# A change to a kernel

A Trainium2 kernel in Tile. Each change is traced through the code before it is run; then its result is given, and at the end why.

## The inputs

From the reference program:

~~~python
D_MODEL = 1024
BATCH = 1
SEQ = 512
DEPTH = 2
DEC_BATCH = 8
DEC_SEQ = 1
PAST_LEN = 1024
PAGE_SIZE = 128
N_A = DEPTH // 2
N_B = DEPTH - N_A
MEM_TOKENS = 256
MEM_HEADS = 4
MEM_W = D_MODEL // 4
MEM_HD = MEM_W // MEM_HEADS
MIX_MAIN = D_MODEL - MEM_W
RET_HEADS = 6
RET_HD = MIX_MAIN // RET_HEADS
RET_CHUNK = 128
SWA_HEADS = 12
SWA_KV_HEADS = 4
SWA_HD = MIX_MAIN // SWA_HEADS
WINDOW = 128
D_FF = 4 * D_MODEL
EPS = 1e-6
kernel_name = 'yoco_retention_swa_sink_memory_decoder'
F32 = jnp.float32
_drawn_inputs = setup_inputs
def setup_inputs(seed: int = 0) -> dict:
    key = jax.random.key(seed)
    ks = jax.random.split(key, 24)
    nrm = lambda k, shape, s: s * jax.random.normal(k, shape, jnp.float32)
    gain = lambda k, shape: 1.0 + 0.02 * jax.random.normal(k, shape, jnp.float32)
    return {
        'x_prompt': nrm(ks[0], (BATCH, SEQ, D_MODEL), 1.0),
        'x_sample': nrm(ks[1], (DEC_BATCH, DEC_SEQ, D_MODEL), 1.0),
        'cache_mem_k': nrm(ks[2], (DEPTH, DEC_BATCH, MEM_TOKENS, MEM_HEADS, MEM_HD), 1.0),
        'cache_mem_v': nrm(ks[3], (DEPTH, DEC_BATCH, MEM_TOKENS, MEM_HEADS, MEM_HD), 1.0),
        'state_ret': nrm(ks[4], (N_A, DEC_BATCH, RET_HEADS, RET_HD, RET_HD), 0.3),
        'cache_swa_k': nrm(ks[5], (DEC_BATCH, WINDOW, SWA_KV_HEADS, SWA_HD), 1.0),
        'cache_swa_v': nrm(ks[6], (DEC_BATCH, WINDOW, SWA_KV_HEADS, SWA_HD), 1.0),
        'mem_prompt': nrm(ks[7], (BATCH, MEM_TOKENS, D_MODEL), 1.0),
        'norm_mix': gain(ks[8], (DEPTH, D_MODEL)),
        'w_in_a': nrm(ks[9], (N_A, D_MODEL, 4 * MIX_MAIN + MEM_W), D_MODEL ** -0.5),
        'w_out_a': nrm(ks[10], (N_A, MIX_MAIN + MEM_W, D_MODEL), (MIX_MAIN + MEM_W) ** -0.5),
        'w_in_b': nrm(ks[11], (N_B, D_MODEL, MIX_MAIN + MEM_W), D_MODEL ** -0.5),
        'w_out_b': nrm(ks[12], (N_B, MIX_MAIN + MEM_W, D_MODEL), (MIX_MAIN + MEM_W) ** -0.5),
        'attn_sinks': nrm(ks[13], (N_B, SWA_HEADS), 1.0),
        'norm_mem': gain(ks[14], (DEPTH, D_MODEL)),
        'w_mem_kv': nrm(ks[15], (DEPTH, D_MODEL, 2 * MEM_W), D_MODEL ** -0.5),
        'norm_kv': gain(ks[16], (D_MODEL,)),
        'w_kv': nrm(ks[17], (D_MODEL, 2 * SWA_KV_HEADS * SWA_HD), D_MODEL ** -0.5),
        'norm_mlp': gain(ks[18], (DEPTH, D_MODEL)),
        'w_up': nrm(ks[19], (DEPTH, D_MODEL, D_FF), D_MODEL ** -0.5),
        'w_down': nrm(ks[20], (DEPTH, D_FF, D_MODEL), D_FF ** -0.5),
        'norm_final': gain(ks[21], (D_MODEL,)),
    }
def setup_inputs(seed=0):
    import zlib
    import numpy as np
    out = dict(_drawn_inputs(seed))
    spreads = {}
    factors = {'attn_sinks': 2.854, 'norm_mem': 2.773, 'norm_kv': 7.772, 'norm_final': 7.513}
    for name, (base, spread) in spreads.items():
        noise = np.random.default_rng([zlib.crc32(name.encode()), seed]).standard_normal(out[name].shape)
        drawn = base * np.exp(spread * noise) if base else spread * noise
        out[name] = jnp.asarray(drawn.astype(out[name].dtype))
    for name, factor in factors.items():
        out[name] = (out[name] * factor).astype(out[name].dtype)
    return out
~~~

## The kernel

This version passes the check below. Parts that the changes do not touch are left out, as marked.

~~~python
import itertools
import math
from contextlib import ExitStack, contextmanager
from functools import partial
import numpy as np
import concourse.bacc as bacc
import concourse.bass as bass
import concourse.tile as tile
from concourse import mybir
from concourse.bass_utils import run_bass_kernel_spmd
F32 = mybir.dt.float32
F32R = mybir.dt.float32r
I32 = mybir.dt.int32
AF = mybir.ActivationFunctionType
ALU = mybir.AluOpType
AX = mybir.AxisListType
P = 128
D = 1024
KT = D // P
T = 512
NB = 8
TT = T + NB
HALVES = (slice(0, T // 2), slice(T // 2, TT))
EVEN = TT // 2
MEM = 256
RH = 6
NCH = T // P
SH = 12
FFG = 4
FK = 8
UK = KT // 2
EPS = 1e-6
NEG = -1e30
DK = P ** -0.5
SCALE = 64 ** -0.5
RS = -8192.0
ROLE_7 = ('mm', 'mm', 'ws')
BUFS_F = dict(blk=2, u=5, t=5, ws=2)
ROLE_D = ('wt', 'ot')
ORDER_F = "uddudduddudd"
ENG_UL = "vvvvvvvv"
ENG_T = "vvvp"
ENG_L = "vvpppvp"
ENG_R = dict(a='ppppvppv', m='pppppppv', f='pppppppv', b='vvvvvpvv', y='vppppppv')
ENG_B = "pvvvvvvv"
ENG_W = "pvppppvp"
BUFS_W = dict(wr=3, wh=3, wl=3)
BUFS_A = dict(blk=2, qkv=6, wp=2, mp=4, wpT=3, qw=1, kvs=1, ld=5)
BANKS = dict(mm=3, ws=2, wt=2, ot=1)
ORDER_A = "mhhhmhhhshkkhshkhshshkkkakhaakghhaghhhggghg"
ROLE_W = "mm"
BUFS_B = dict(blk=2, wp=3, mp=4, wpT=6, ld=5)
TAIL_P = (3, 5, 7)
STORES = ((1, 3, 5, 7), (0, 2, 4, 7))
KEEP = 4
POOL_W = (1, 4, 5)
POOL_N = (0, 1)
ORDER_B = "kasakkskasqqsaqwqwqwwqWwWWwWooSSSoSowWWowoWWoo"
def alibi_slopes(n):
    def pow2(m):
        start = 2.0 ** (-8.0 / m)
        return [start ** (i + 1) for i in range(m)]
    if math.log2(n).is_integer():
        s = pow2(n)
    else:
        c = 2 ** int(math.floor(math.log2(n)))
        s = pow2(c) + pow2(2 * c)[0::2][: n - c]
    return np.asarray(s, np.float32)
SLOPES = alibi_slopes(SH)
LOG_G = np.log1p(-(2.0 ** (-5.0 - np.arange(RH)))).astype(np.float32)
G1 = [float(x) for x in np.exp(LOG_G)]
GC = [float(x) for x in np.exp(np.float32(P) * LOG_G)]
def head_of(blk, half):
    return 6 * (blk // 3) + 3 * half + blk % 3
GAINS = ("mix0", "mix1", "mem0", "mem1", "kv", "mlp0", "mlp1", "final")
def constants():
    idx = np.arange(P, dtype=np.float32)
    diff = idx[None, :] - idx[:, None]
    dec = np.where(diff >= 0, np.exp(np.maximum(diff, 0)[None] * LOG_G[:, None, None]), 0.0)
    wq = np.exp((idx + 1.0)[None, :] * LOG_G[:, None])
    dist = idx[:, None] + P - np.arange(2 * P, dtype=np.float32)[None, :]
    sb = np.zeros((P, P + 1), np.float32)
    msk = np.zeros((P, 2, P), np.float32)
    for j in range(4):
        for h in range(SH):
            sb[32 * j + h] = -SLOPES[h] * (P - np.arange(P + 1, dtype=np.float32))
    for b in range(NB):
        msk[b, b // 4, 32 * (b % 4):32 * (b % 4) + 32] = 1.0
    groups = {
        "c": {"ident": np.eye(P), "ones": np.ones((P, 1))},
        "ca": {"decay": (dec * DK).transpose(1, 0, 2), "wq": np.broadcast_to(wq[None], (P, RH, P)),
               "wk": np.exp((P - 1.0 - idx)[:, None] * LOG_G[None, :]) * DK},
        "cb": {"nd": np.where((dist >= 0) & (dist <= P), -dist, NEG), "sbias": sb, "msk": msk},
    }
    return {g: {n: np.ascontiguousarray(a, np.float32).reshape(P, -1) for n, a in c.items()} for g, c in groups.items()}
CONSTS = constants()
def build(tc, d, o):
    nc = tc.nc
    with ExitStack() as ctx:
        pool = lambda name, bufs, **kw: ctx.enter_context(tc.tile_pool(name=name, bufs=bufs, **kw))
        cp = pool("cp", 1)
        wp = pool("wp", 1)
        hp = pool("hp", 11)
# ... lines 104 to 109 left out
        def phase(name, **tags):
            with tc.tile_pool(name=name, bufs=1) as w:
                now["w"], now["tags"] = w, tags
                yield
        def ps(name, role):
            return pp.tile([P, 512], F32, name=name, tag=role, bufs=banks[role])
        def half(name, dt=F32, shape=None):
            return hp.tile(shape or [P, 4, TT], dt, name=name, tag="half")
        def blk(name, shape=None, tag="blk", dt=F32):
            return now["w"].tile(shape or [P, TT], dt, name=name, tag=tag, bufs=now["tags"][tag])
        def ld(name, shape):
            return blk(name, shape, "ld")
        def engine(choice, i, turn=0):
            return nc.gpsimd if choice[len(choice) // 2 * (turn % 2) + i] == "p" else nc.vector
        def small(name, shape, tag=None):
            return sp.tile(shape, F32, name=name, tag=tag or name)
        f = lambda ap: ap.bitcast(F32)
        v2 = lambda ap: ap.rearrange("p (a b) -> p a b", a=2)
        class Pair:
            def __init__(self, name):
                self.name, self.t = name, {}
            def _at(self, part, kt):
                k = part, kt // 4
                if k not in self.t:
                    self.t[k] = half(f"{self.name}{part}{kt // 4}", F32R)
                return self.t[k][:, kt % 4, :]
            def hi(self, kt, sl=slice(0, TT), rows=slice(0, P)):
                return self._at("h", kt)[rows, sl]
            def lo(self, kt, sl=slice(0, TT), rows=slice(0, P)):
                return self._at("l", kt)[rows, sl]
            def put(self, kt, src, sl=slice(0, TT), rows=slice(0, P), eng=nc.vector):
                nc.scalar.copy(out=self.hi(kt, sl, rows), in_=src)
                eng.tensor_sub(out=self.lo(kt, sl, rows), in0=src, in1=f(self.hi(kt, sl, rows)))
        gains = cp.tile([P, len(GAINS), KT], F32, name="gains")
        sinks = cp.tile([P, SH + 1], F32, name="sinks")
        xs = cp.tile([P, KT, TT], F32, name="xs")
        x = [xs[:, kt, :] for kt in range(KT)]
        nc.sync.dma_start(out=gains, in_=d["gains"])
        def const(group, get):
            n = sum(a.shape[1] for a in CONSTS[group].values())
            t = get([P, n], F32, name=group)
            nc.sync.dma_start(out=t, in_=d[group])
            out, i = [], 0
            for a in CONSTS[group].values():
                out.append(t[:, i:i + a.shape[1]])
                i += a.shape[1]
            return out
        ident, ones = const("c", cp.tile)
        def gain(name, kt):
            return gains[:, GAINS.index(name), kt:kt + 1]
        def chunk(src, n, name, place=None, eng=nc.vector, by=None):
            raw = wp.tile([P, n], F32, name=f"{name}r", tag="wr", bufs=BUFS_W["wr"])
            wh, wl = place or (wp.tile([P, n], F32R, name=f"{name}{i}", tag=f"w{i}", bufs=BUFS_W[f"w{i}"]) for i in "hl")
            def fill(s=slice(0, n)):
                nc.sync.dma_start(out=raw[:, s], in_=src[:, s])
                if by:
                    w = raw.rearrange("p (k c) -> p k c", k=KT)
                    nc.gpsimd.tensor_tensor(out=w, in0=w, in1=gains[:, GAINS.index(by), :].unsqueeze(2).to_broadcast([P, KT, n // KT]),
                                            op=ALU.mult)
                nc.scalar.copy(out=wh[:, s], in_=raw[:, s])
                eng.tensor_sub(out=wl[:, s], in0=raw[:, s], in1=f(wh[:, s]))
            return (wh, wl), fill
        def weights(*args, **kw):
            w, fill = chunk(*args, **kw)
            fill()
            return w
        def part(name, s, role="mm"):
            return ps(f"{name}{s}", role)[:, :HALVES[s].stop - HALVES[s].start]
        def product(t, w, act, b, s, order, nb, k):
            wh, wl = w
            for kt in order:
                ws = slice((b * len(k) + kt) * P, (b * len(k) + kt + 1) * P)
                for m, (w, a) in enumerate(((wh, act.hi), (wh, act.lo), (wl, act.hi))):
                    nc.tensor.matmul(t, w[:, ws], a(kt, HALVES[s]), start=kt == k[0] and m == 0, stop=kt == k[-1] and m == 2)
        def project(src, act, name, order=range(KT), nb=1, by=None):
            w = weights(src, len(order) * nb * P, name, by=by)
            for b in range(nb):
                for s, ts in enumerate(HALVES):
                    t = part(f"{name}{b}", s)
                    product(t, w, act, b, s, order, nb, order)
                    yield b, ts, t
        def split(a, kt, g):
            nc.scalar.mul(out=a.hi(kt), in_=x[kt], mul=gain(g, kt))
            nc.vector.scalar_tensor_tensor(
                out=a.lo(kt), in0=x[kt], scalar=gain(g, kt), in1=f(a.hi(kt)), op0=ALU.mult, op1=ALU.subtract)
        def cut(op, j, src, eng):
            h, l = op[:, 0, j, :], op[:, 1, j, :]
            nc.scalar.copy(out=h, in_=src)
            eng.tensor_sub(out=l, in0=src, in1=f(h))
        def operands(name, g, scale):
            op, first = {}, {}
            left, right = slice(0, EVEN), slice(EVEN, TT)
            def combine(i, j, x0, x1, alu):
                t = blk(f"{name}t{i}{j}", [P, EVEN], "t")
                engine(ENG_T, (5, 7, 6, 4).index(i)).tensor_tensor(out=t, in0=x0, in1=x1, op=alu)
                put(i, j, t)
                return t
            def put(i, j, src):
                if i not in op:
                    op[i] = half(f"{name}{i}", F32R, [P, 2, UK, EVEN])
                cut(op[i], j, src, engine(ENG_L, i - 1))
            for kt in range(KT):
                j = kt % UK
                y = blk(f"{name}xg{kt}", tag="u")
                nc.vector.scalar_tensor_tensor(out=y, in0=x[kt], scalar=gain(g, kt), in1=scale, op0=ALU.mult, op1=ALU.mult)
                if kt < UK:
                    first[j] = y
                    put(1, j, y[:, left])
                    combine(5, j, y[:, right], y[:, left], ALU.subtract)
                else:
                    b11, b12, b21, b22 = first[j][:, left], first[j][:, right], y[:, left], y[:, right]
                    t = combine(7, j, b22, b12, ALU.subtract)
# ... lines 222 to 226 left out
        def times(t, w, op, more=False):
            nj = op.shape[2]
            for j in range(nj):
                c = slice(j * P, j * P + P)
                for m, (i, a) in enumerate(((0, 0), (0, 1), (1, 0))):
                    nc.tensor.matmul(t, w[i][:, c], op[:, a, j, :], start=not more and j == 0 and m == 0,
                                     stop=j == nj - 1 and m == 2, skip_group_check=more)
        def seven(src, op, u, name, turn):
            n = UK * P
            raw = [wp.tile([P, KT * P], F32, name=f"{name}r{i}", tag="wr", bufs=BUFS_W["wr"]) for i in range(2)]
# ... lines 237 to 240 left out
            def parts(ids, t):
                h, l = (wp.tile([P, KT * P], F32R, name=f"{name}{i}{ids[0]}", tag=f"w{i}", bufs=BUFS_W[f"w{i}"]) for i in "hl")
                c = slice(0, len(ids) * n)
                nc.scalar.copy(out=h[:, c], in_=t)
                engine(ENG_UL, (1, 5, 3, 4).index(ids[0]), turn).tensor_sub(out=l[:, c], in0=t, in1=f(h[:, c]))
                for i, k in enumerate(ids):
                    ws[k] = h[:, i * n:i * n + n], l[:, i * n:i * n + n]
            def total(i, x0, x1, alu):
                engine(ENG_W, i, turn).tensor_tensor(out=s[i], in0=x0, in1=x1, op=alu)
# ... lines 250 to 292 left out
        class Rms:
            def __init__(self, n, cw, name, tag, direct=False):
                self.n, self.cw, self.name, self.tag, self.direct = n, cw, name, tag, direct
                self.sums = [blk(f"{name}acc", [P, n], tag)]
            def add(self, kt, src):
                acc = self.sums[0]
                sq = acc if kt == 0 else blk(f"{self.name}sq{kt}", [P, self.n], self.tag)
                nc.scalar.square(out=sq, in_=src)
                if kt == KT - 1 and self.direct:
                    self.sums.append(sq)
                elif kt:
                    engine(ENG_R[self.name[0]], 0 if self.direct else kt).tensor_add(out=acc, in0=acc, in1=sq)
            def finish(self, before=None):
# ... lines 306 to 319 left out
                r = rp.tile([P, n], F32, name=f"{name}r", tag="rms")
# ... lines 321 to 323 left out
                    t = ps(f"{name}mt{i}", "wt")
# ... lines 325 to 329 left out
        def rms(name, tag="blk"):
            m = Rms(TT, TT // 5, name, tag)
            for kt in range(KT):
                m.add(kt, x[kt])
            return m
        def evac(out, ts, t, r, scale=1.0):
            nc.vector.scalar_tensor_tensor(out=out[:, ts], in0=t, scalar=scale, in1=r[:, ts], op0=ALU.mult, op1=ALU.mult)
        def normed(m, jobs):
            y, r = m.finish()
            for out, scale in jobs:
                nc.vector.scalar_tensor_tensor(out=out, in0=out, scalar=scale, in1=r, op0=ALU.mult, op1=ALU.mult)
            now["norm"] = y, r
            return r
        def first(m, jobs, scale=1.0, by=None):
            for src, act, name, out in jobs:
                for _, ts, t in project(src, act, name, by=by):
                    nc.scalar.copy(out=out[:, ts], in_=t)
            return normed(m, [(j[-1], scale) for j in jobs])
        def residual(mb, ts, t):
            nc.vector.tensor_add(out=x[mb][:, ts], in0=t, in1=x[mb][:, ts])
        memkv, memx, ca, cb = {}, {}, {}, {}
        def mem_load():
            t = half("memx", shape=[P, KT, MEM])
            nc.sync.dma_start(out=t, in_=d["memT"])
            memx["x"] = [t[:, kt, :] for kt in range(KT)]
        def mem_rms():
            m = Rms(MEM, P, "mem", "qkv")
            for kt in range(KT):
                m.add(kt, memx["x"][kt])
            rt, r = m.finish()
            memx["rt"] = now["w"].tile([P, 2], F32, name="mem_rt")
            memx["r"] = now["w"].tile([P, MEM], F32, name="mem_r")
            nc.vector.tensor_scalar(out=memx["rt"], in0=rt, scalar1=1.0 / RS, scalar2=None, op0=ALU.mult)
            nc.vector.tensor_copy(out=memx["r"], in_=r)
        def mem_kv(l):
# ... lines 365 to 374 left out
            kT = keep.tile([P, 2, MEM], F32, name=f"memk{l}")
            v = keep.tile([P, 2, MEM], F32, name=f"memv{l}")
# ... lines 377 to 400 left out
        def side_by_side(*pairs):
            last = None
            for pair in pairs:
                for m in reversed(pair):
                    i = m()
                    if last is not None:
                        tc.add_manual_dep(i.ins, last.ins.name, mybir.DependencyInfo(
                            mybir.DependencyClass.NoSync, mybir.DependencyReason.DATA), reason="side by side")
                    last = i
        def mem_attention(l, qm, out):
            kT, v = memkv[l]
            rows = [slice(0, 64), slice(64, P)]
            for bl in range(2):
                p = {}
                for qp in range(2):
                    s = [ps(f"ms{l}{bl}{hh}{qp}", "ws").rearrange("p (b m) -> p b m", b=2) for hh in range(2)]
                    side_by_side(*([partial(nc.tensor.matmul, s[hh][:, b, :], qm[bl][r, (2 * qp + b) * P:(2 * qp + b + 1) * P], kT[r, bl, :],
                                            start=True, stop=True) for hh, r in enumerate(rows)] for b in range(2)))
                    for hh in range(2):
                        t = p[hh, qp] = blk(f"p{l}{bl}{hh}{qp}", [P, 2, MEM], "mp")
                        nm, sm, ri = (small(n, [P, 2]) for n in ("nm", "sm", "ri"))
                        nc.vector.tensor_reduce(out=nm, in_=s[hh], axis=AX.X, op=ALU.max, negate=True)
                        for b in range(2):
                            nc.scalar.activation(out=t[:, b, :], in_=s[hh][:, b, :], func=AF.Exp,
                                                 bias=nm[:, b:b + 1], accum_out=sm[:, b:b + 1])
                        nc.vector.reciprocal(out=ri, in_=sm)
                        for b in range(2):
                            nc.vector.tensor_scalar(out=t[:, b, :], in0=t[:, b, :], scalar1=ri[:, b:b + 1], scalar2=None, op0=ALU.mult)
                yield
                pv = ps(f"mo{l}{bl}", "ot")
                for mh in range(2):
                    pT = []
                    for hh in range(2):
                        t = ps(f"mt{l}{bl}{hh}{mh}", "wt")
                        for qb in range(NCH):
                            nc.tensor.transpose(t[:, qb * P:qb * P + P], p[hh, qb // 2][:, qb % 2, mh * P:mh * P + P], ident)
                        pT.append(blk(f"mpT{l}{bl}{hh}{mh}", [P, T], "wpT"))
                        (nc.scalar.copy if hh else nc.vector.tensor_copy)(out=pT[hh], in_=t)
                    side_by_side([partial(nc.tensor.matmul, pv[r, :], v[:, mh, (2 * bl + hh) * 64:(2 * bl + hh) * 64 + 64], pT[hh],
                                          start=mh == 0, stop=mh == 1) for hh, r in enumerate(rows)])
                out.put(6 + bl, pv, slice(0, T))
                yield
        def mem_sample(l, qm, out):
            qdm = now["w"].tile([P, 2, NB, 32], F32, name="qdm")
            nc.gpsimd.memset(qdm, 0.0)
            for bl in range(2):
                for hh in range(2):
                    r = slice(64 * hh, 64 * hh + 64)
                    nc.vector.tensor_copy(out=qdm[r, bl, :, 2 * bl + hh], in_=qm[bl][r, T:TT])
            for g in range(2):
                s = ps(f"ss{l}{g}", "ws")[:, 0:MEM]
                for j in range(4):
                    kc = ld(f"kc{l}{g}{j}", [P, 2, MEM])
                    nc.sync.dma_start(out=kc, in_=d["mem_k"][l, :, 4 * g + j])
                    for bl in range(2):
                        nc.tensor.matmul(s[32 * j:32 * j + 32, :], qdm[:, bl, 4 * g + j, :], kc[:, bl, :],
                                         start=bl == 0, stop=bl == 1, tile_position=(0, 32 * j))
                p = blk(f"sp{l}{g}", [P, MEM], "wp")
                nm, sm, ri = (small(n, [P, 1]) for n in ("snm", "ssm", "sri"))
                nc.vector.tensor_reduce(out=nm, in_=s, axis=AX.X, op=ALU.max, negate=True)
                nc.scalar.activation(out=p, in_=s, func=AF.Exp, bias=nm, accum_out=sm)
                nc.vector.reciprocal(out=ri, in_=sm)
                nc.vector.tensor_scalar(out=p, in0=p, scalar1=ri, scalar2=None, op0=ALU.mult)
                yield
                t = ps(f"st{l}{g}", "wt")[:, 0:MEM]
                for mh in range(2):
                    nc.tensor.transpose(t[:, mh * P:mh * P + P], p[:, mh * P:mh * P + P], ident)
                pT = blk(f"spT{l}{g}", [P, 2, P], "wpT")
                nc.vector.tensor_copy(out=pT.rearrange("p a b -> p (a b)"), in_=t)
                ov = ps(f"sv{l}{g}", "ot")[:, 0:MEM]
                for j in range(4):
                    vc = ld(f"vc{l}{g}{j}", [P, 2, MEM])
                    nc.sync.dma_start(out=vc, in_=d["mem_v"][l, :, 4 * g + j])
                    for mh in range(2):
                        nc.tensor.matmul(ov[32 * j:32 * j + 32, :], pT[:, mh, 32 * j:32 * j + 32], vc[:, mh, :],
                                         start=mh == 0, stop=mh == 1, tile_position=(0, 32 * j))
                osb = blk(f"so{l}{g}", [P, MEM], "wp")
                nc.scalar.copy(out=osb, in_=ov)
                tv = ps(f"sx{l}{g}", "wt")[:, 0:MEM].rearrange("p (l j c) -> p l j c", l=2, j=4)
                for bl in range(2):
                    nc.tensor.transpose(tv[:, bl], osb[:, bl * P:bl * P + P], ident)
                res = small("mres", [P, 2, 4])
                for bl in range(2):
                    for hh in range(2):
                        r = slice(64 * hh, 64 * hh + 64)
                        nc.vector.tensor_copy(out=res[r, bl, :], in_=tv[r, bl, :, 2 * bl + hh])
                for bl in range(2):
                    out.put(6 + bl, res[:, bl, :], slice(T + 4 * g, T + 4 * g + 4))
                yield
        def retention(h, q, k, v, out):
            fl = lambda a: a.rearrange("p a b -> p (a b)")
            tok = [blk(f"{s}tok{h}", [P, NCH, P], "wp") for s in "kv"]
            for i, src in enumerate((k, v)):
                t = ps(f"rt{h}{i}", "wt")
                for n in range(NCH):
                    nc.tensor.transpose(t[:, n * P:n * P + P], src[:, n * P:n * P + P], ident)
                if i == 0:
                    nc.scalar.mul(out=fl(tok[0]), in_=t, mul=ca["wk"][:, h:h + 1])
                else:
                    nc.scalar.copy(out=fl(tok[1]), in_=t)
            ktok, vtok = tok
            qw = blk(f"qw{h}", [P, NCH - 1, P], "qw")
            nc.gpsimd.tensor_mul(out=qw, in0=q[:, P:T].rearrange("p (n q) -> p n q", q=P),
                                 in1=ca["wq"][:, h:h + 1, :].to_broadcast([P, NCH - 1, P]))
            t = ps(f"rs{h}", "ws")
            for n in range(NCH):
                cs = slice(n * P, n * P + P)
                nc.tensor.matmul(t[:, cs], k[:, cs], q[:, cs], start=True, stop=True)
            st = blk(f"sc{h}", [P, NCH, P], "wpT")
            nc.vector.tensor_mul(out=st, in0=t.rearrange("p (n q) -> p n q", n=NCH),
                                 in1=ca["decay"][:, h:h + 1, :].to_broadcast([P, NCH, P]))
            t = ps(f"rk{h}", "ws")
            for n in range(NCH):
                nc.tensor.matmul(t[:, n * P:n * P + P], ktok[:, n, :], vtok[:, n, :], start=True, stop=True)
            S = blk(f"S{h}", [P, NCH, P], "wpT")
            nc.vector.tensor_copy(out=S[:, 0, :], in_=t[:, 0:P])
            for n in range(1, NCH):
                nc.vector.scalar_tensor_tensor(out=S[:, n, :], in0=S[:, n - 1, :], scalar=GC[h],
                                               in1=t[:, n * P:n * P + P], op0=ALU.mult, op1=ALU.add)
            nc.gpsimd.dma_start(out=o["ret_p"][:, h, :], in_=S[:, NCH - 1, :])
            s0 = []
            ks = small("ks", [P, NB])
            nc.vector.tensor_scalar(out=ks, in0=k[:, T:TT], scalar1=DK, scalar2=None, op0=ALU.mult)
            for g in range(2):
                t = ps(f"rb{h}{g}", "wt").rearrange("p (b e) -> p b e", e=P)
                gs = slice(4 * g, 4 * g + 4)
                s0.append(ld(f"s0{h}{g}", [P, 4, P]))
                nc.sync.dma_start(out=s0[g], in_=d["S0"][:, h, gs])
                for j in range(4):
                    b = T + 4 * g + j
                    nc.tensor.transpose(t[:, j, :], v[:, b:b + 1].to_broadcast([P, P]), ident)
                kv = blk(f"kvs{h}{g}", [P, 4, P], "kvs")
                nc.vector.tensor_tensor(out=kv, in0=t, in1=ks[:, gs].unsqueeze(2).to_broadcast([P, 4, P]), op=ALU.mult)
                nc.vector.scalar_tensor_tensor(out=s0[g], in0=s0[g], scalar=G1[h], in1=kv, op0=ALU.mult, op1=ALU.add)
                nc.gpsimd.dma_start(out=o["ret_s"][:, h, gs], in_=s0[g])
            NG = NCH + 2
            to, ts = ps(f"ro{h}", "ot"), ps(f"rp{h}", "ws")
            for n in range(NCH):
                nc.tensor.matmul(to[:, n * P:n * P + P], st[:, n, :], vtok[:, n, :], start=True, stop=n == 0)
                if n:
                    nc.tensor.matmul(to[:, n * P:n * P + P], qw[:, n - 1, :], S[:, n - 1, :], start=False, stop=True)
            for b in range(NB):
                j, g = b % 4, b // 4
                nc.tensor.matmul(ts[32 * j:32 * j + 32, g * P:g * P + P], q[:, T + b:T + b + 1].to_broadcast([P, 32]),
                                 s0[g][:, j, :], start=True, stop=True, tile_position=(0, 32 * j))
            sl = lambda n: to[:, n * P:n * P + P] if n < NCH else ts[:, (n - NCH) * P:(n - NCH) * P + P]
            bs = small("bs", [P, NG, 6])
            mv = small("mv", [P, NG, 2])
# ... lines 549 to 551 left out
            a, y = (small(f"gn{i}", [P, NG]) for i in "ay")
            nc.vector.tensor_scalar(out=a, in0=mv[:, :, 1], scalar1=EPS, scalar2=None, op0=ALU.add)
            rsqrt(y, a)
            nc.vector.tensor_scalar(out=y, in0=y, scalar1=1.0 / RS, scalar2=None, op0=ALU.mult)
            on = blk(f"on{h}", [P, NCH, P], "wp"), blk(f"op{h}", [P, 2, P], "kvs")
            for n in range(NG):
                nc.vector.tensor_scalar(out=on[n // NCH][:, n % NCH, :], in0=sl(n), scalar1=mv[:, n, 0:1], scalar2=y[:, n:n + 1],
                                        op0=ALU.subtract, op1=ALU.mult)
            tx, ty = ps(f"rx{h}", "wt"), ps(f"ry{h}", "wt")
            for n in range(NG):
                nc.tensor.transpose((tx if n < NCH else ty)[:, (n % NCH) * P:(n % NCH) * P + P], on[n // NCH][:, n % NCH, :], ident)
            nc.scalar.copy(out=out[:, 0:T], in_=tx)
            nc.vector.tensor_copy(out=out[:, T:TT].rearrange("p (g j) -> p g j", g=2),
                                  in_=ty[:, 0:2 * P].rearrange("p (g j c) -> p g j c", g=2, j=4)[:, :, :, 0])
        def win_pair(kb, q, kT, vt, out, role):
            rows = [slice(0, 64), slice(64, P)]
            for qb in range(NCH):
                qs = slice(qb * P, qb * P + P)
                k0 = 0 if qb else P
                ks = slice((qb - 1) * P + k0, qb * P + P)
                kbs = range(k0 // P, 2)
                ot = ps(f"wo{kb}{qb}", "ot")
                s = [[ps(f"ws{kb}{qb}{hh}{i}", role if i else "ws").rearrange("p (b m) -> p b m", b=2) for i in range(2)]
                     for hh in range(2)]
                sv = [[s[hh][i // 2][:, i % 2, k0:] for i in range(3)] for hh in range(2)]
                side_by_side(*([partial(nc.tensor.matmul, sv[hh][i], q[3 * kb + i][r, qs], kT[r, ks], start=True, stop=True)
                                for hh, r in enumerate(rows)] for i in range(3)))
                p = blk(f"wp{kb}{qb}", [P, 6, 2 * P], "wp")
                pv = p[:, :, k0:]
                for j in range(6):
                    nc.vector.scalar_tensor_tensor(out=pv[:, j, :], in0=cb["nd"][:, k0:], scalar=float(SLOPES[6 * kb + j]),
                                                   in1=sv[j // 3][j % 3], op0=ALU.mult, op1=ALU.add)
                m, nm, sm, es = (small(f"w{i}", [P, 6]) for i in ("m", "nm", "sm", "es"))
                sk = sinks[:, 6 * kb:6 * kb + 6]
                nc.vector.tensor_reduce(out=m, in_=pv, axis=AX.X, op=ALU.max)
                nc.vector.tensor_max(out=m, in0=m, in1=sk)
                nc.vector.tensor_scalar(out=nm, in0=m, scalar1=-1.0, scalar2=None, op0=ALU.mult)
                nc.vector.tensor_sub(out=es, in0=sk, in1=m)
                nc.scalar.activation(out=es, in_=es, func=AF.Exp)
                for j in range(6):
                    nc.scalar.activation(out=pv[:, j, :], in_=pv[:, j, :], func=AF.Exp, bias=nm[:, j:j + 1],
                                         accum_out=sm[:, j:j + 1])
                nc.vector.tensor_add(out=sm, in0=sm, in1=es)
                nc.vector.reciprocal(out=sm, in_=sm)
                for j in range(6):
                    (nc.gpsimd if j % 3 in POOL_N else nc.vector).tensor_scalar(
                        out=pv[:, j, :], in0=pv[:, j, :], scalar1=sm[:, j:j + 1], scalar2=1.0, op0=ALU.mult, op1=ALU.mult)
                yield
                for kk in kbs:
                    pT = []
                    for hh in range(2):
                        t = ps(f"wt{kb}{qb}{hh}{kk}", "wt")
                        for i in range(3):
                            nc.tensor.transpose(t[:, i * P:i * P + P], p[:, 3 * hh + i, kk * P:kk * P + P], ident)
                        pT.append(blk(f"wpT{kb}{qb}{hh}{kk}", [P, 3 * P], "wpT"))
                        nc.scalar.copy(out=pT[hh], in_=t[:, 0:3 * P])
                    side_by_side([partial(nc.tensor.matmul, ot[r, 0:3 * P], vt[:, qb - 1 + kk, (2 * kb + hh) * 64:(2 * kb + hh) * 64 + 64],
                                          pT[hh], start=kk == k0 // P, stop=kk == 1) for hh, r in enumerate(rows)])
                for i in range(3):
                    out.put(3 * kb + i, ot[:, i * P:i * P + P], qs)
                yield
        def win_sample(q, kT, vs, out):
            for i in range(6):
                for hh in range(2):
                    r = slice(64 * hh, 64 * hh + 64)
                    nc.vector.tensor_copy(out=cb["qdw"][r, i // 3, :, head_of(i, hh)], in_=q[i][r, T:TT])
            tn = ps("wsn", "wt")[0:NB, 0:MEM]
            for i in range(2):
                nc.tensor.transpose(tn[:, i * P:i * P + P], vs[:, i, :], ident)
            vn = small("wvn", [NB, MEM])
            nc.vector.tensor_copy(out=vn, in_=tn)
            nc.gpsimd.dma_start(out=o["swa_vs"][P - 1], in_=vn)
            for g in range(2):
                s = ps(f"wss{g}", "ws")[:, 0:P + 1]
                for j2 in range(2):
                    b0 = 4 * g + 2 * j2
                    kc = ld(f"kwc{g}{j2}", [P, 2, 2, P + 1])
                    nc.sync.dma_start(out=kc[:, :, :, 0:P], in_=d["swa_k"][:, :, b0:b0 + 2])
                    for kb in range(2):
                        nc.vector.tensor_copy(out=kc[:, kb, :, P], in_=kT[kb][:, T + b0:T + b0 + 2])
                    nc.gpsimd.dma_start(out=o["swa_ks"][:, :, b0:b0 + 2], in_=kc[:, :, :, 1:P + 1])
                    for j in range(2 * j2, 2 * j2 + 2):
                        for kb in range(2):
                            nc.tensor.matmul(s[32 * j:32 * j + 32, :], cb["qdw"][:, kb, 4 * g + j, :], kc[:, kb, j % 2, :],
                                             start=kb == 0, stop=kb == 1, tile_position=(0, 32 * j))
                p = blk(f"wsp{g}", [P, P + 1], "wp")
                nc.vector.tensor_add(out=p, in0=s, in1=cb["sbias"])
                m, nm, sm, es = (small(f"ws{i}", [P, 1]) for i in ("m", "nm", "sm", "es"))
                sk = sinks[:, SH:SH + 1]
                nc.vector.tensor_reduce(out=m, in_=p, axis=AX.X, op=ALU.max)
                nc.vector.tensor_max(out=m, in0=m, in1=sk)
                nc.vector.tensor_scalar(out=nm, in0=m, scalar1=-1.0, scalar2=None, op0=ALU.mult)
                nc.scalar.activation(out=es, in_=nm, func=AF.Exp, bias=sk)
                nc.scalar.activation(out=p, in_=p, func=AF.Exp, bias=nm, accum_out=sm)
                nc.vector.tensor_add(out=sm, in0=sm, in1=es)
                nc.vector.reciprocal(out=sm, in_=sm)
                nc.vector.tensor_scalar(out=p, in0=p, scalar1=sm, scalar2=None, op0=ALU.mult)
                yield
                t = ps(f"wst{g}", "wt")
                nc.tensor.transpose(t[:, 0:P], p[:, 0:P], ident)
                nc.tensor.transpose(t[0:NB, P:2 * P], p[:, P:P + 1].to_broadcast([P, NB]), ident)
                pT = blk(f"wspT{g}", [P, P], "wpT")
                nc.scalar.copy(out=pT, in_=t[:, 0:P])
                pn = small("wpn", [NB, P])
                nc.vector.tensor_mul(out=pn, in0=t[0:NB, P:2 * P], in1=cb["msk"][0:NB, g, :])
                ov = ps(f"wso{g}", "ot")[:, 0:MEM]
                nc.tensor.matmul(ov, pn, vn, start=True, stop=False, skip_group_check=True)
                for j in range(4):
                    if j % 2 == 0:
                        b0 = 4 * g + j
                        vc = ld(f"vwc{b0}", [P, 2, MEM])
                        nc.sync.dma_start(out=vc, in_=d["swa_v"][:, b0:b0 + 2])
                        nc.gpsimd.dma_start(out=o["swa_vs"][0:P - 1, b0:b0 + 2], in_=vc[1:P])
                    nc.tensor.matmul(ov[32 * j:32 * j + 32, :], pT[:, 32 * j:32 * j + 32], vc[:, j % 2, :],
                                     start=False, stop=j == 3, tile_position=(0, 32 * j), skip_group_check=True)
                osb = blk(f"wsosb{g}", [P, MEM], "wp")
                nc.scalar.copy(out=osb, in_=ov)
                tv = ps(f"wsx{g}", "wt")[:, 0:MEM].rearrange("p (l j c) -> p l j c", l=2, j=4)
                for kb in range(2):
                    nc.tensor.transpose(tv[:, kb], osb[:, kb * P:kb * P + P], ident)
                res = small("wres", [P, 6, 4])
                for i in range(6):
# ... lines 674 to 679 left out
        def mlp(l, last):
# ... lines 681 to 684 left out
            def up(g, hid):
                for n in range(0, FK, 2):
                    u = [blk(f"u{l}{g}{n}{i}", tag="u") for i in range(2)]
                    seven([d["w_up"][l, g * FK + n + i] for i in range(2)], op, u, f"u{l}{g}{n}", n // 2)
                    if not r:
                        r.append(m.finish(before)[1])
                    for i in range(2):
                        nc.vector.scalar_tensor_tensor(out=u[i], in0=u[i], scalar=0.0, in1=r[0], op0=ALU.max, op1=ALU.mult)
                        nc.scalar.square(out=u[i], in_=u[i])
                        hid.put(n + i, u[i])
                    yield
            def down(g, hid):
                for mb in range(KT):
                    w = weights(d["w_down"][l, g, mb], FK * P, f"d{l}{g}{mb}")
                    for s, ts in enumerate(HALVES):
                        t = part(f"d{l}{g}{mb}", s, ROLE_D[s])
                        product(t, w, hid, 0, s, range(FK), 1, range(FK))
                        residual(mb, ts, t)
                    yield
            def down_last(g, hid):
# ... lines 705 to 709 left out
                for s, ts in enumerate(HALVES):
                    n = ts.stop - ts.start
                    m = Rms(n, n // 4, f"y{s}", "t", s == 1)
                    for mb in range(KT):
# ... lines 714 to 716 left out
                        m.add(mb, x[mb][:, ts])
                        nc.scalar.mul(out=x[mb][:, ts], in_=x[mb][:, ts], mul=gain("final", mb))
                        next(norm, None)
                    norm = final(m, s, ts)
                for _ in norm:
                    pass
            high = now["w"].tile([P, 4, 4, TT], F32R, name=f"hid{l}")
            def room(g):
                hid = Pair(f"hid{l}{g}")
                if g % 2:
                    hid.t.update({(part, i): high[:, 2 * j + i] for j, part in enumerate("hl") for i in range(2)})
                return hid
# ... lines 729 to 731 left out
            for g in range(1, FFG):
                run(ORDER_F, u=up(g, hids[g]), d=down(g - 1, hids[g - 1]))
            if last:
                down_last(FFG - 1, hids[FFG - 1])
            else:
                for _ in down(FFG - 1, hids[FFG - 1]):
                    pass
        def run(order, **work):
            for w in order:
                next(work[w], None)
            for w in work.values():
                for _ in w:
                    pass
        def layer_a():
            idle = blk("idle", [P, 512], "qkv").bitcast(mybir.dt.bfloat16)[:, 0:512]
            nc.vector.memset(idle, 0.0)
            t = ps("idle", "ot")
            for _ in range(10):
                nc.tensor.matmul(t, idle[:, 0:P], idle, start=True, stop=True)
# ... lines 751 to 756 left out
            chunks = [chunk(d["w_in_a"][i], D, f"qm{i}") for i in range(2)]
            acc = {(i, s): part(f"qm{i}", s, "ws" if i and s else "mm") for i in range(2) for s in range(2)}
            for kt in range(KT):
                if kt % 2 == 0:
# ... lines 761 to 764 left out
                for (i, s), t in acc.items():
                    product(t, chunks[i][0], a, 0, s, [kt], 1, range(KT))
            m = Rms(TT, TT // 5, "a", "qkv")
            for kt in range(KT):
                m.add(kt, x[kt])
            for (i, s), t in acc.items():
                nc.scalar.copy(out=qm[i][:, HALVES[s]], in_=t)
            r = normed(m, [(q, SCALE) for q in qm])
            decay, wq, ca["wk"] = const("ca", now["w"].tile)
# ... lines 774 to 776 left out
            def heads():
                for h in range(RH):
                    qkv = [blk(f"{s}{h}", tag="qkv") for s in "qkv"]
                    for i in range(3):
                        for _, ts, t in project(d["w_in_a"][2 + 3 * h + i], a, f"qkv{h}{i}"):
                            evac(qkv[i], ts, t, r)
                        if i < 2:
                            yield
                    retention(h, *qkv, oret[h])
                    yield
            def gate(h):
                gt = blk(f"gt{h}")
                for _, ts, t in project(d["w_in_a"][20 + h], a, f"ga{h}"):
                    evac(gt, ts, t, r, 0.5)
                th = blk(f"th{h}")
                nc.scalar.activation(out=th, in_=gt, func=AF.Tanh)
                nc.vector.scalar_tensor_tensor(out=gt, in0=th, scalar=1.0, in1=gt, op0=ALU.add, op1=ALU.mult)
                nc.vector.tensor_mul(out=gt, in0=gt, in1=oret[h])
                out.put(h, gt)
            def memory():
                mem_load()
                yield
                mem_rms()
                yield
            run(ORDER_A, h=heads(), g=(gate(h) for h in range(RH)), m=memory(), k=(step for l in range(2) for step in mem_kv(l)),
                s=mem_sample(0, qm, out), a=mem_attention(0, qm, out))
            for mb in range(KT):
                for _, ts, t in project(d["w_out_a"][mb], out, f"oa{mb}", [6, 7, 0, 1, 2, 3, 4, 5]):
                    residual(mb, ts, t)
        def layer_b():
            b = Pair("b")
            for kt in range(KT):
                b.put(kt, x[kt], eng=engine(ENG_B, kt))
            m = rms("b", "wp")
            r = None
            sb = now["w"].tile
            cb["qdw"] = sb([P, 2, NB, 32], F32, name="qdw")
            nc.gpsimd.memset(cb["qdw"], 0.0)
            cb["nd"], cb["sbias"], msk = const("cb", sb)
            cb["msk"] = msk.rearrange("p (g q) -> p g q", g=2)
            qb_ = [half(f"qb{i}") for i in range(2)]
            q = [qb_[i // 4][:, i % 4, :] for i in range(8)]
            qm = q[6:8]
            kvb = half("kvb", shape=[P, 4 * TT])
            kT = [kvb[:, i * TT:(i + 1) * TT] for i in range(2)]
            vt = kvb[:, 2 * TT:2 * TT + NCH * MEM].rearrange("p (n e) -> p n e", n=NCH)
            vT = [blk(f"vT{i}") for i in range(2)]
            vs = small("vs", [P, 2, NB])
            out = Pair("ob")
            def project_kv(i):
                for _, ts, t in project(d["w_kv"][i], b, f"kv{i}", by="kv"):
                    evac((kT + vT)[i], ts, t, r)
                if i == 1:
                    nc.gpsimd.dma_start(out=o["swa_kp"],
                                        in_=kvb[:, 0:2 * TT].rearrange("p (i t) -> p i t", i=2)[:, :, T - P:T])
                if i == 3:
                    for n in range(2):
                        t = ps(f"vtokp{n}", "wt")
                        for m in range(2):
                            for i in range(2):
                                nc.tensor.transpose(t[:, m * MEM + i * P:m * MEM + i * P + P],
                                                    vT[i][:, (2 * n + m) * P:(2 * n + m + 1) * P], ident)
                        nc.scalar.copy(out=vt[:, 2 * n:2 * n + 2, :].rearrange("p b e -> p (b e)"), in_=t)
                    nc.gpsimd.dma_start(out=o["swa_vp"], in_=vt[:, NCH - 1, :])
                    for i in range(2):
                        nc.vector.tensor_copy(out=vs[:, i, :], in_=vT[i][:, T:TT])
            def project_q(i):
                for _, ts, t in project(d["w_in_b"][i], b, f"qb{i}", by="mix1"):
                    evac(q[i], ts, t, r, SCALE)
            r = first(m, [(d["w_in_b"][6 + i], b, f"qb{6 + i}", qm[i]) for i in range(2)], SCALE, "mix1")
            src = lambda mb: (d["w_out_b"][mb], KT * P, f"ob{mb}")
            order = [6, 7, 0, 1, 2, 3, 4, 5]
            ahead = []
            def project_out(mb, s):
                if s == 0:
                    t = half(f"obw{mb}", F32R, [P, 2, KT * P]) if mb < KEEP else None
                    ahead.append(weights(*src(mb), t if t is None else [t[:, 0], t[:, 1]], nc.gpsimd if mb in POOL_W else nc.vector))
                t = part(f"ob{mb}", s)
                product(t, ahead[mb], out, 0, s, order, 1, order)
                residual(mb, HALVES[s], t)
            run(ORDER_B, k=(project_kv(i) for i in range(4)), q=(project_q(i) for i in range(6)),
                w=win_pair(0, q, kT[0], vt, out, ROLE_W), W=win_pair(1, q, kT[1], vt, out, ROLE_W),
                s=mem_sample(1, qm, out), S=win_sample(q, kT, vs, out), a=mem_attention(1, qm, out),
                o=(project_out(mb, 0) for mb in range(KEEP + 3)))
            for mb in range(KEEP + 3):
                project_out(mb, 1)
            for mb in range(KEEP + 3, KT):
                for _, ts, t in project(d["w_out_b"][mb], out, f"ob{mb}", order):
                    residual(mb, ts, t)
        def final(m, s, ts):
            r = m.finish()[1]
            for kt in range(KT):
                y = x[kt][:, ts]
                (nc.vector if s and kt not in TAIL_P else nc.gpsimd).tensor_mul(out=y, in0=y, in1=r)
                if kt in STORES[s]:
                    k = slice(max((i for i in STORES[s] if i < kt), default=-1) + 1, kt + 1)
                    nc.sync.dma_start(out=o["yT"][:, k, ts], in_=xs[:, k, ts])
                yield
        with phase("A", **BUFS_A):
            layer_a()
        with phase("FA", **BUFS_F):
            mlp(0, False)
        with phase("B", **BUFS_B):
            layer_b()
        with phase("FB", **BUFS_F):
            mlp(1, True)
OUTS = {
    "yT": (P, KT, TT), "ret_p": (P, RH, P), "ret_s": (P, RH, NB, P), "swa_kp": (P, 2, P), "swa_vp": (P, MEM),
    "swa_ks": (P, 2, NB, P), "swa_vs": (P, NB, MEM), "mem_k": (2, P, 2, MEM), "mem_v": (2, P, 2, MEM),
}
def _fm(a):
    return a.T.reshape(-1, P, a.shape[0]).transpose(1, 0, 2)
def _tiles(w, n=P):
    k, m = w.shape
    return w.reshape(k // P, P, m // n, n).transpose(2, 1, 0, 3).reshape(m // n, P, -1)
def kernel(**inputs):
    i = {k: np.asarray(v) for k, v in inputs.items()}
    heads = [head_of(b, s) for b in range(6) for s in range(2)]
    cols = np.concatenate([np.arange(64 * h, 64 * h + 64) for h in heads] + [np.arange(768, 1024)])
    blocks_a = [24, 25] + [j * 6 + h for h in range(RH) for j in range(3)] + list(range(18, 24))
    g = {"mix0": i["norm_mix"][0], "mix1": i["norm_mix"][1], "mem0": i["norm_mem"][0], "mem1": i["norm_mem"][1],
         "kv": i["norm_kv"], "mlp0": i["norm_mlp"][0], "mlp1": i["norm_mlp"][1], "final": i["norm_final"]}
    sinks = np.zeros((P, SH + 1), np.float32)
    sinks[:, :SH] = i["attn_sinks"][0][None]
    for j in range(4):
        sinks[32 * j:32 * j + SH, SH] = i["attn_sinks"][0]
# ... lines 903 to 925 left out
    for n, a in arrays.items():
        feed[f"in_{n}"] = np.ascontiguousarray(a)
        d[n] = nc.dram_tensor(f"in_{n}", a.shape, F32, kind="ExternalInput").ap()
    for n, s in OUTS.items():
        o[n] = nc.dram_tensor(f"out_{n}", s, F32, kind="ExternalOutput").ap()
# ... lines 931 to 933 left out
    z = {n: np.asarray(res[f"out_{n}"]) for n in OUTS}
    y = z["yT"].transpose(2, 1, 0).reshape(TT, D)
    return (
        np.ascontiguousarray(y[:T]).reshape(1, T, D),
# ... lines 938 to 948 left out
~~~

## The check

Each version is built for the chip and then run in the instruction-level simulator with its race detector on. The run must end, and the outputs must be finite and agree with the reference within bounds. A version can fail by a data race, a semaphore race, a deadlock, NaN or inf, wrong values, a read of memory that it has not written, or a refusal by the build. The simulator fills memory that was never written with NaN and refuses most reads of bytes that still belong to an earlier tile. Tile gives a tile its slot at its first write; tiles of one tag take their slots in the order in which the code first writes them, while other ready work may be reordered; a deadlock over slots is found when the kernel is built.

## Change 1, to the kernel above

~~~diff
--- before.py
+++ after.py
@@ -54,8 +54,8 @@
 STORES = ((1, 3, 5, 7), (0, 2, 4, 7))
 KEEP = 4
 POOL_W = (1, 4, 5)
-POOL_N = (0, 1)
-ORDER_B = "kasakkskasqqsaqwqwqwwqWwWWwWooSSSoSowWWowoWWoo"
+ACT_N = (2, 5)
+ORDER_B = "kaksqaqsqwakwswkwaqwswqwqWwWSWoSWoSWoSWoWoWoo"
 def alibi_slopes(n):
     def pow2(m):
         start = 2.0 ** (-8.0 / m)
@@ -594,8 +594,10 @@
                 nc.vector.tensor_add(out=sm, in0=sm, in1=es)
                 nc.vector.reciprocal(out=sm, in_=sm)
                 for j in range(6):
-                    (nc.gpsimd if j % 3 in POOL_N else nc.vector).tensor_scalar(
-                        out=pv[:, j, :], in0=pv[:, j, :], scalar1=sm[:, j:j + 1], scalar2=1.0, op0=ALU.mult, op1=ALU.mult)
+                    if j in ACT_N:
+                        nc.scalar.mul(out=pv[:, j, :], in_=pv[:, j, :], mul=sm[:, j:j + 1])
+                    else:
+                        nc.vector.tensor_scalar(out=pv[:, j, :], in0=pv[:, j, :], scalar1=sm[:, j:j + 1], scalar2=None, op0=ALU.mult)
                 yield
                 for kk in kbs:
                     pT = []
@@ -824,22 +826,21 @@
             vs = small("vs", [P, 2, NB])
             out = Pair("ob")
             def project_kv(i):
+                dst = kT[i] if i < 2 else vT[i - 2]
                 for _, ts, t in project(d["w_kv"][i], b, f"kv{i}", by="kv"):
-                    evac((kT + vT)[i], ts, t, r)
+                    evac(dst, ts, t, r)
                 if i == 1:
                     nc.gpsimd.dma_start(out=o["swa_kp"],
                                         in_=kvb[:, 0:2 * TT].rearrange("p (i t) -> p i t", i=2)[:, :, T - P:T])
+                if i > 1:
+                    t = ps(f"vtokp{i}", "wt")
+                    for n in range(NCH):
+                        nc.tensor.transpose(t[:, n * P:n * P + P], dst[:, n * P:n * P + P], ident)
+                    e = (i - 2) * P
+                    nc.scalar.copy(out=vt[:, :, e:e + P], in_=t.rearrange("p (n e) -> p n e", n=NCH))
+                    nc.vector.tensor_copy(out=vs[:, i - 2, :], in_=dst[:, T:TT])
                 if i == 3:
-                    for n in range(2):
-                        t = ps(f"vtokp{n}", "wt")
-                        for m in range(2):
-                            for i in range(2):
-                                nc.tensor.transpose(t[:, m * MEM + i * P:m * MEM + i * P + P],
-                                                    vT[i][:, (2 * n + m) * P:(2 * n + m + 1) * P], ident)
-                        nc.scalar.copy(out=vt[:, 2 * n:2 * n + 2, :].rearrange("p b e -> p (b e)"), in_=t)
                     nc.gpsimd.dma_start(out=o["swa_vp"], in_=vt[:, NCH - 1, :])
-                    for i in range(2):
-                        nc.vector.tensor_copy(out=vs[:, i, :], in_=vT[i][:, T:TT])
             def project_q(i):
                 for _, ts, t in project(d["w_in_b"][i], b, f"qb{i}", by="mix1"):
                     evac(q[i], ts, t, r, SCALE)
@@ -854,7 +855,7 @@
                 t = part(f"ob{mb}", s)
                 product(t, ahead[mb], out, 0, s, order, 1, order)
                 residual(mb, HALVES[s], t)
-            run(ORDER_B, k=(project_kv(i) for i in range(4)), q=(project_q(i) for i in range(6)),
+            run(ORDER_B, k=(project_kv(i) for i in (0, 2, 1, 3)), q=(project_q(i) for i in range(6)),
                 w=win_pair(0, q, kT[0], vt, out, ROLE_W), W=win_pair(1, q, kT[1], vt, out, ROLE_W),
                 s=mem_sample(1, qm, out), S=win_sample(q, kT, vs, out), a=mem_attention(1, qm, out),
                 o=(project_out(mb, 0) for mb in range(KEEP + 3)))
~~~

### Trace

1. The diff in order.
 - Constants: `POOL_N` goes and `ACT_N = (2, 5)` arrives. `ORDER_B` becomes `"kaksqaqsqwakwswkwaqwswqwqWwWSWoSWoSWoSWoWoWoo"`.
 - `win_pair`: the row scaling of `pv[:, j, :]` by `sm[:, j:j + 1]` (tag `wp`, SBUF) moves to ScalarE for j = 2, 5 and to VectorE for the rest.
 - `project_kv`: `dst` names the target. The transposes into `vt` are done per value block through one `wt` bank, and `vs` is filled per block.
 - `run`: the k jobs go in order 0, 2, 1, 3.

2. The softmax scaling. `nc.scalar.mul(..., mul=sm[:, j:j + 1])` has an SBUF input, an SBUF output and a [P, 1] fp32 scalar. The same form appears in `nc.scalar.mul(out=fl(tok[0]), in_=t, mul=ca["wk"][:, h:h + 1])`, and the Trainium skill's ScalarE page gives scale as an immediate or a per-partition pointer. `sm` is written by `reciprocal` on VectorE before the ScalarE read, and Tile sets that cross-engine wait. All six j are covered once. No printed line still uses `POOL_N`. Legal.

3. The value transposes. For i = 2, `dst = vT[0]`, which is `(kT + vT)[2]`; i = 3 gives `vT[1]`. Trips n = 0, 1, 2, 3 write `t[:, 0:128]`, `[128:256]`, `[256:384]`, `[384:512]`, so 512 fp32 = 2048 bytes fill one bank. The copy goes to `vt[:, :, e:e + P]` with e = 0 or 128, shape [P, 4, 128], and `t.rearrange("p (n e) -> p n e", n=NCH)` has the same shape. Old layout: block i of token tile n went to `vt[:, n, i*128:...]`. Identical content. `vs[:, i - 2, :]` matches too.

4. Does kv order 0, 2, 1, 3 export anything early? At i = 1, `swa_kp` reads kT[0] and kT[1]; kv0 ran first and kv1 has just been evacuated. At i = 3, `swa_vp` reads both halves of `vt[:, 3, :]`, with kv2 two jobs earlier. Both exports find their bytes written.

5. Operands of w. Before the first `w` the order gives k0, a, k2, s, q0, a, q1, s, q2. Step w1 reads `q[0..2]` and `kT[0]`, which are written. Step w2 reads `vt[..., 0:128]` for kb = 0, written by k2. The letters `w` number eight, which is 2 per qb times 4, and the eighth stands right after the first `W`. So blocks 0..2 of `out`, tokens 0:512, are complete before any `o`.

6. Operands of W and S. All six q and all four k letters precede the first `W`, so `q[3..5]`, `kT[1]` and `vt[..., 128:256]` exist. S comes later and finds `vs` and `kT` columns T: written.

7. Slots. Pool `hp` has 11 slots: b takes 4, qb 2, kvb 1, out 4. The `obw` halves start at the first `o`, after the last reader of b (the last q), so four slots come free. Tag `wp` (3 bufs): at the fourth `s`, the live tiles are the sample p, the w5 tile and `osb`, three. At the second `S`, they are wsp0, the W3 tile and `wsosb0`, three. It fits. The `a` letters number four, so blocks 6 and 7 are complete for tokens 0:512 well before `o`.

8. Operands of o. Which W steps precede the first `o`? The tail is `W w W S W o S W o S W o S W o W o W o o`. The first `o` follows the third `W`. In `win_pair`, the yields run as follows:
 - W1: scores and softmax, qb = 0.
 - W2: PV and `out.put(3 * kb + i, ..., qs)` for qb = 0, tokens 0:128.
 - W3: scores and softmax, qb = 1, no put.
 - W4: PV and put for qb = 1, tokens 128:256.

9. What does the first `o` read? `project_out(0, 0)` calls `product(t, ahead[mb], out, 0, s, order, 1, order)` with s = 0, and `a(kt, HALVES[s])` has `HALVES[0] = slice(0, 256)`. For kt = 3, 4, 5 it reads `out.hi` and `out.lo` at tokens 0:256. Tokens 128:256 of those blocks come from W4, which the code issues after this `o`. The old order `"...WwWWwWoo..."` had four W before its first `o`, and that satisfied the read.

10. Could Tile repair this? Tile derives dependencies from program order. The put in W4 comes after the matmul in the code, so it becomes a write after a read and waits for the matmul. No reordering can put it first.

11. What do the bytes hold? The tiles `obh0` (kt 0..3) and `obh1` (kt 4..7), and their `l` twins, already have slots from puts to blocks 0..2 and 6..7. Inside them, kt = 3, 4, 5 at tokens 128:256 have not been written by this tile. The 11 slots of `hp` were used in earlier phases, so the bytes belong to an earlier tile, or are unwritten NaN. Either way the read is of bytes that nobody has written under this tile.

12. Later `o` letters: the second follows W4, so its half-0 tokens are complete, as are those of the rest. `project_out(mb, 1)` runs after `run` has drained everything. Only mb = 0 is hit.

13. Weighing. The scaling, the transposes, the kv order and the slot counts close. The single fault is certain on every schedule: the first `o` consumes blocks 3..5, tokens 128:256, one W step too early. The forecast is a refused read of unwritten or stale tile bytes, met before any output comparison.

Verdict before the run: it reads memory that it has not written, or goes out of bounds (chance of passing: 3 in 100).

### Result

The version read memory that it had not written, or went out of bounds.

~~~text
RuntimeError: Attempt to read data for sbuf tensor obh0_8601 (id: 888) accessed memory that's potentially conflicting with
  - hid02l1_5950 (line 117, 
~~~

## Trying a fix

Steps 8 and 9 found this fault. `obh0` is the high tile of blocks 0..3, so its unwritten part is block 3, tokens 128:256; the old owner named is `hid02l1`, and the message is cut after `line 117`. The fourth `W` must precede the first `o`.

~~~diff
--- before.py
+++ after.py
@@ -56,5 +56,5 @@
 POOL_W = (1, 4, 5)
 ACT_N = (2, 5)
-ORDER_B = "kaksqaqsqwakwswkwaqwswqwqWwWSWoSWoSWoSWoWoWoo"
+ORDER_B = "kaksqaqsqwakwswkwaqwswqwqWwWSWSWooSWoSWoWoWoo"
 def alibi_slopes(n):
     def pow2(m):
~~~

With four `W` letters before the first `o`, blocks 3..5 hold tokens 0:256 when `project_out(0, 0)` reads them. The letters still number eight `W`, four `S` and seven `o`. An `o` takes no `wp` slot, so the three-buffer count stands, and the `obw` halves still come after the last reader of `b`. The remaining risk is a later fault that the refused read hid, in the sample path or the outputs. Chance of passing: 90 in 100.

The patched version passed the check.

The run confirms that four `W` before the first `o` suffice; the patched version was not run on a chip. The patch cures the fault by moving only the first `o`, from before the second `S` and the fourth `W` to right after them. Any place after the fourth `W` would serve it.

"its unwritten part is block 3, tokens 128:256" is too narrow: that is the unwritten part that the first `o` reads. Block 3's tokens from 256 on were unwritten too.

## Why change 1 failed

The rule is Tile's, which takes dependencies from the order in which the code issues the accesses: a read traced before the write is ordered before it, so no schedule can help. Before the change, `ORDER_B` had enough `W` letters ahead of its first `o`.

A chip would be harmed too (not run). The code orders the matmul before the puts, so stale products would enter `x[0]` for tokens 128:256.

The trace in hindsight. The forecast was right. Step 8 decided it by mapping the `W` letters to yields, and step 9 by setting `HALVES[0]` against the missing put.

Step 11 left open whether the bytes were an earlier tile's or never written. The message settles it for `obh0`: they belonged to an earlier tile. The patched version, which changes only `ORDER_B`, passed with the ScalarE scaling, the value transposes and the kv order in place, which supports the trace's closures on them. No second fault showed.

To carry over. When an order string that interleaves generators is changed, count for each consumer letter how many yields of every producer precede it, and compare the token range it reads with the ranges already put.
